# A change to a kernel

A Trainium2 kernel in raw Bass for eight cores. Each change is traced through the code before it is run; then its result is given, and at the end why.

## The inputs

From the reference program:

~~~python
D_MODEL = 2048
BATCH = 1
SEQ = 8192
DEPTH = 1
HEAD_DIM = 128
N_Q_HEADS = 8
N_KV_HEADS = 2
Q_PER_KV = N_Q_HEADS // N_KV_HEADS
Q_BLOCK = 128
GRID_W = 64
ROPE_THETA = 10000.0
ROPE_PAIRS = HEAD_DIM // 4
GMLP_GROUPS = 4
GMLP_GROUP_DIM = 128
GMLP_WIDTH = GMLP_GROUPS * GMLP_GROUP_DIM
CHUNK = 128
MEM_TOKENS = 256
N_MEM_HEADS = 4
MEM_WIDTH = N_MEM_HEADS * HEAD_DIM
N_BRANCHES = 3
D_FF = 4 * D_MODEL
EPS = 1e-6
ATTN_Q_W = N_Q_HEADS * HEAD_DIM
ATTN_KV_W = N_KV_HEADS * HEAD_DIM
SPLITS = [ATTN_Q_W, ATTN_KV_W, ATTN_KV_W, 2 * GMLP_WIDTH, MEM_WIDTH, N_BRANCHES * D_MODEL]
IN_W = sum(SPLITS)
SPLIT_IDX = list(np.cumsum(SPLITS)[:-1].tolist())
kernel_name = "hybrid_gated_attn_gmlp_memxattn_encoder"
def setup_inputs(seed: int = 0) -> dict:
    key = jax.random.key(seed)
    ks = jax.random.split(key, 24)
    f32 = jnp.float32
    def w(k, shape, fan_in, scale=1.0):
        return jax.random.normal(k, shape, f32) * (scale * fan_in ** -0.5)
    def gain(k, shape):
        return 1.0 + 0.02 * jax.random.normal(k, shape, f32)
    L = DEPTH
    return {
        "x": jax.random.normal(ks[0], (BATCH, SEQ, D_MODEL), f32),
        "mem": jax.random.normal(ks[1], (BATCH, MEM_TOKENS, D_MODEL), f32),
        "norm_mix": gain(ks[2], (L, D_MODEL)),
        "w_in": w(ks[3], (L, D_MODEL, IN_W), D_MODEL),
        "q_norm": gain(ks[4], (L, HEAD_DIM)),
        "k_norm": gain(ks[5], (L, HEAD_DIM)),
        "sgu_norm": gain(ks[6], (L, GMLP_WIDTH)),
        "w_spatial": w(ks[7], (L, GMLP_GROUPS, CHUNK, CHUNK), CHUNK),
        "b_spatial": 1.0 + 0.02 * jax.random.normal(ks[8], (L, GMLP_GROUPS, CHUNK), f32),
        "mem_norm": gain(ks[9], (L, D_MODEL)),
        "w_mem_kv": w(ks[10], (L, D_MODEL, 2 * MEM_WIDTH), D_MODEL),
        "mq_norm": gain(ks[11], (L, HEAD_DIM)),
        "mk_norm": gain(ks[12], (L, HEAD_DIM)),
        "w_attn_o": w(ks[13], (L, ATTN_Q_W, D_MODEL), ATTN_Q_W),
        "w_gmlp_o": w(ks[14], (L, GMLP_WIDTH, D_MODEL), GMLP_WIDTH),
        "w_mem_o": w(ks[15], (L, MEM_WIDTH, D_MODEL), MEM_WIDTH),
        "w_out": w(ks[16], (L, D_MODEL, D_MODEL), D_MODEL, 0.5),
        "norm_ffn": gain(ks[17], (L, D_MODEL)),
        "w_ffn_up": w(ks[18], (L, D_MODEL, D_FF), D_MODEL),
        "w_ffn_down": w(ks[19], (L, D_FF, D_MODEL), D_FF, 0.5),
    }
~~~

## The kernel

This version passes the check below. Parts that the changes do not touch are left out, as marked.

~~~python
import contextlib
import math
import numpy as np
import concourse.bass as bass
import concourse.mybir as mybir
from concourse.bass_utils import run_bass_kernel_spmd
F32 = mybir.dt.float32
BF16 = mybir.dt.bfloat16
AF = mybir.ActivationFunctionType
ALU = mybir.AluOpType
AX = mybir.AxisListType
NCORES = 8
S = 8192
D = 2048
TOK = S // NCORES
EPS = 1e-6
SCALE = 128.0 ** -0.5
ARENA_KB = 206.5
NT = 16
# ... lines 20 to 23 left out
    def wait_ge(self, sem, value):
        if value > self.passed.get(sem.name, 0):
            self.passed[sem.name] = value
            self.engine.wait_ge(sem, value)
class Steps:
# ... lines 29 to 31 left out
    def up(self):
        self.n += 1
        return self.sem
def build():
# ... lines 36 to 43 left out
    cos_q = din("cos_q", [128, 8, 128])
    sin_q = din("sin_q", [128, 8, 128])
    ident_d = din("ident", [128, 128])
# ... lines 47 to 55 left out
    wq_d = din("wq", [128, 16, 1024])
# ... lines 57 to 67 left out
    def B(off_kb, shape, dt):
        if off_kb >= 108:
            off_kb += 0.5
        isz = 4 if dt == F32 else 2
        n = int(np.prod(shape))
        off = int(off_kb * 1024)
        assert off % 4 == 0 and off + n * isz <= ARENA_KB * 1024
        a = arena[:, off // 2: off // 2 + n * isz // 2]
        if dt == F32:
            a = a.bitcast(F32)
        if len(shape) == 2:
            a = a.rearrange("p (a b) -> p a b", b=shape[1])
        elif len(shape) == 3:
            a = a.rearrange("p (a b c) -> p a b c", b=shape[1], c=shape[2])
        return a
    def bank(i, n=1):
        return psum[:, 512 * i:512 * (i + n)]
    def bank16(i):
        return psum[:, 512 * i:512 * (i + 1)].bitcast(BF16)
    sems = {}
    def sg(name):
        if name not in sems:
            sems[name] = st.enter_context(nc.semaphore(name))
        return sems[name]
    def bc(ap, shape):
        return ap.broadcast_to(shape)
    ident = B(0, [128], BF16)
# ... lines 95 to 104 left out
    g_mix = [gvec[:, c:c + 1] for c in range(16)]
    g_mem = [gvec[:, 16 + c:17 + c] for c in range(16)]
    g_ffn = [gvec[:, 32 + c:33 + c] for c in range(16)]
    g_q, g_k, g_mq, g_mk = (grow[:, i] for i in range(4))
    hT = B(12, [16, 1024], BF16)
    xres = B(12, [16, 1024], F32)
    KT = B(44, [2, 8192], BF16)
# ... lines 112 to 123 stand in the diff
    k_b = B(28, [4, 256], F32)
    sqs = [B(32, [8, 256], BF16), B(36, [8, 256], BF16)]
    krope = [B(40, [4, 256], BF16), B(42, [4, 256], BF16)]
# ... lines 127 to 130 left out
    epsq = [B(125.75, [4], F32), B(126, [4], F32)]
    tcol = B(127, [2, 64], F32)
    trow = [B(128, [2, 4, 64], F32), B(130, [2, 4, 64], F32)]
    r_bc = [B(134, [512], F32), B(136, [512], F32)]
# ... lines 135 to 158 stand in the diff
    NU = len(units)
    NS = 64 * NU
    NG = -(-NS // GS)
# ... lines 162 to 169 left out
    mem_ms, m_half = small[:, 8:10], small[:, 12:16]
    m_sq, m_qn = B(76, [512], F32), B(78, [512], F32)
# ... lines 172 to 178 stand in the diff
    vss, vrs = (B(70 + 0.25 * i, [8], F32) for i in range(2))
    vn = [B(71, [512], BF16), B(72, [512], BF16)]
# ... lines 181 to 201 left out
    ZVB = (0, 1, 4, 5)
    ysrc = [(attnT, 8, 48), (gmT, 4, 56), (memoT, 4, 60)]
# ... lines 204 to 210 stand in the diff
    f_u, f_c11 = B(202, [512], F32), B(204, [512], F32)
    f_c22, f_r = B(7, [512], F32), B(9, [512], F32)
# ... lines 213 to 220 left out
    for G_ in range(4):
        seq += [("up", f_up(L), L, i) for L in range(max(1, 4 * G_), 4 * G_ + 4) for i in range(2)]
# ... lines 223 to 265 left out
        return ap.rearrange("p (h d) -> p h d", d=128)
    def group(g):
# ... lines 268 to 273 stand in the diff
        return 16 * (H // 4 + (1 if H % 4 >= 2 else 0))
    def tensor_program(pe):
        w = Gate(pe)
        def mm(out, lhsT, rhs, start, stop):
            return pe.matmul(out, lhsT=lhsT, rhs=rhs, start=start, stop=stop)
        def tr(out, in_):
            return pe.transpose(out=out, in_=in_, identity=ident)
        def kv_mm(T, sub):
# ... lines 282 to 288 stand in the diff
        def stat_burst(T, j):
            if j == 2:
                w.wait_ge(sg("sq_dve"), T + 1)
            else:
# ... lines 293 to 298 stand in the diff
                    i = pe.matmul(psum[:, o:o + 1], lhsT=sqs[j % 2][:, k, 128 * s2:128 * s2 + 128], rhs=ones[:, 0:1],
                                  start=j == 0 and s2 == 0 and k == 0, stop=j % 2 == 1 and k == 7, skip_group_check=True)
# ... lines 301 to 307 stand in the diff
                       bc(sdt[T % 2][:, sub:sub + 1], [128, 128]), identF, True, True)
            i.then_inc(sg("stbc"), 1)
# ... lines 310 to 320 stand in the diff
            for hh in range(2):
                w.wait_ge(sg(f"d_x{hh}{q}"), 16)
                for c in range(4 * q, 4 * q + 4):
                    w.wait_ge(sg("wkv_g"), c + 1)
                    for sub in (2 * hh, 2 * hh + 1):
                        i = mm(bank(KVB[sub]), xs[hh][:, c, (sub % 2) * 128:(sub % 2) * 128 + 128], wkv_g[:, c], c == 0, c == 15)
                        if c == 15:
# ... lines 328 to 391 stand in the diff
            m.then_inc(sg("scores"), 1)
        def values(g, u):
            hk = units[u][0] // 4
# ... lines 395 to 401 stand in the diff
                    m = pe.matmul(psum[:, out_at(j):out_at(j) + 129], lhsT=pp[g % 4][:, i, j * 128:(j + 1) * 128],
                                  rhs=V[:, kt, 128 * hk:128 * hk + 129], start=(kt == 0 and j in (3, 0)), stop=kt == 63,
                                  skip_group_check=True)
# ... lines 405 to 413 stand in the diff
        for g in range(NG):
            if ahead <= g + NB and ahead < NG:
                scores(ahead)
                ahead += 1
            w.wait_ge(sg("exp"), g + 1)
            for k, u in enumerate(sorted({n // 64 for n in group(g)})):
                if k == 1 and ahead < NG:
                    scores(ahead)
# ... lines 422 to 803 left out
    def scalar_program(act):
        w = Gate(act)
        def ev(out, in_, func, **kw):
            return act.activation(out=out, in_=in_, func=func, **kw)
        def squares(T, j):
            H = 2 * T + j // 2
            if H < 2:
                w.wait_ge(sg(f"d_x{H}{2 * (j % 2)}"), 16)
                w.wait_ge(sg(f"d_x{H}{2 * (j % 2) + 1}"), 16)
            else:
                w.wait_ge(x_sem(H), x_val(H))
            w.wait_ge(sg("burst"), 4 * T + j - 1)
            ev(sqs[j % 2], xs[H % 4][:, 8 * (j % 2):8 * (j % 2) + 8], AF.Square).then_inc(sg("sq_act"), 1)
        def stat_root(T):
            w.wait_ge(sg("burst"), 4 * T + 4)
# ... lines 819 to 829 stand in the diff
            w.wait_ge(sg("kv_mm"), 4 * T + sub + 1)
            ev(kvK[T % 2][:, sub], psum[:, 512 * KVB[sub]:512 * KVB[sub] + 256], AF.Copy, scale=r)
            ev(V[:, T * 4 + sub].rearrange("p (a b) -> p a b", b=129)[:, :, 0:128],
               psum[:, 512 * KVB[sub] + 256:512 * KVB[sub] + 512].rearrange("p (a b) -> p a b", b=128), AF.Copy,
               scale=r).then_inc(sg("kv_out"), 1)
        def k_sq_half(T, i):
            hs = slice(2 * i, 2 * i + 2)
            w.wait_ge(sg("kv_out"), 4 * T + 2 * i + 2)
            w.wait_ge(sg("k_ss"), 2 * (T - 1) + i + 1)
            ev(k_sq[:, hs], kvK[T % 2][:, hs], AF.Square).then_inc(sg("k_sq"), 1)
# ... lines 840 to 883 stand in the diff
            w.wait_ge(sg("epsq"), tt // 4 + 1)
            ev(q_sd[b], q_ss[b], AF.Sqrt, scale=1.0 / 128.0,
               bias=epsq[tt // 4][:, tt % 4:tt % 4 + 1]).then_inc(sg("q_sd"), 1)
        def q_scale(tt):
            b = tt % 2
# ... lines 889 to 906 stand in the diff
            ev(pp[g % 4][:, 0:n], bank(GS * (g % NB), n).rearrange("p (a b) -> p a b", b=512), AF.Exp, scale=SCALE).then_inc(sg("exp"), 1)
        def nh_sq(n, b):
# ... lines 909 to 914 left out
            if n < 8:
                ev(m_sq, bank(b), AF.Square).then_inc(sg("nh_sq"), 1)
            else:
                ev(m_sq, bank(b), AF.Square, scale=mem_rs[:, n - 8:n - 7]).then_inc(sg("nh_sq"), 1)
        def zu_gelu(i):
            j, t = i // 2, i % 2
            w.wait_ge(sg("zu_mm"), i + 1)
            ev(uT[:, j, t * 512:(t + 1) * 512], bank(i % 2), AF.Gelu_apprx_tanh).then_inc(sg("gelu"), 1)
# ... lines 923 to 934 left out
        ev(vm[:, 0], bank(VMB[0]), AF.Copy, scale=mem_rs[:, 0:1]).then_inc(sg("vm_cp"), 1)
        zu_gelu(6)
        w.wait_ge(sg("mem_proj"), 4)
        ev(vm[:, 1], bank(VMB[1]), AF.Copy, scale=mem_rs[:, 1:2]).then_inc(sg("vm_cp"), 1)
        zu_gelu(7)
        def m_exp(u):
            w.wait_ge(sg("m_scores"), u + 1)
            ev(pm_[u], bank(MSB[u % 2], 2).rearrange("p (a b) -> p a b", b=512), AF.Exp, scale=SCALE * 128.0).then_inc(sg("m_exp"), 1)
        def zv_gelu(tt):
            w.wait_ge(sg("zv_mm"), tt + 1)
            ev(vg[tt], bank(ZVB[tt % 4]), AF.Gelu_apprx_tanh).then_inc(sg("gelu"), 1)
            w.wait_ge(sg("gelu"), 8 + tt + 1)
            ev(vsq, vg[tt], AF.Square, accum_out=vss[:, tt:tt + 1]).then_inc(sg("v_ss"), 1)
        def sigmoid(it, br):
# ... lines 949 to 951 left out
            ev(gs[it % 2][br], bank(n % 2), AF.Sigmoid).then_inc(sg("sig"), 1)
        for u in range(8):
            m_exp(u)
        for tt in range(8):
# ... lines 956 to 959 left out
        for p in range(NGP):
# ... lines 961 to 965 left out
            ev(g[0], bank(bb), AF.Sigmoid).then_inc(sg("sig"), 1)
# ... lines 967 to 972 left out
        for u in range(32):
# ... lines 974 to 977 left out
            if u == 18:
                w.wait_ge(sg("ssq"), 16)
                ev(r2a[0], bank(6), AF.Sqrt, scale=1.0 / D, bias=eps_col).then_inc(sg("r2a"), 1)
        w.wait_ge(sg("ssq"), 32)
        ev(r2a[1], bank(7), AF.Sqrt, scale=1.0 / D, bias=eps_col).then_inc(sg("r2a"), 1)
        for t in range(2):
            for jj in range(4):
# ... lines 985 to 987 left out
                ev(rsq[a % 2], bank(4 + jj % 2), AF.Relu).then_inc(sg("relu"), 1)
# ... lines 989 to 991 left out
                ev(hid[:, jj, t * 512:(t + 1) * 512], rsq[a % 2], AF.Square).then_inc(sg("hid"), 1)
        def square_to_hid(p, k, of):
# ... lines 994 to 998 left out
            ev(hid[:, j, t * 512:(t + 1) * 512], of, AF.Square).then_inc(sg("hid"), 1)
        def ffn_u(p):
# ... lines 1001 to 1005 left out
            ev(f_u, bank(UPB[p % 2][1]), AF.Copy).then_inc(sg("fu1"), 1)
        for p in range(NSEQ):
# ... lines 1008 to 1015 left out
            ev(f_r, bank(bb), AF.Relu).then_inc(sg("c21"), 1)
# ... lines 1017 to 1020 left out
            ev(f_r, bank(ba), AF.Relu).then_inc(sg("c12"), 1)
# ... lines 1022 to 1024 left out
            ev(f_c11, f_c11, AF.Relu).then_inc(sg("r11"), 1)
# ... lines 1026 to 1028 left out
            ev(f_c22, f_c22, AF.Relu).then_inc(sg("r22"), 1)
            w.wait_ge(sg("r22"), n + 1)
            square_to_hid(p, 3, f_c22)
    def vector_program(dve):
        w = Gate(dve)
        step = Steps(sg("dve_step"))
        def tt_(out, in0, in1, op):
            return dve.tensor_tensor(out=out, in0=in0, in1=in1, op=op)
        def own():
            w.wait_ge(step.sem, step.n)
# ... lines 1039 to 1045 stand in the diff
            for c in range(4 * q, 4 * q + 4):
                dve.tensor_scalar(out=wkv_g[:, c], in0=wkv_f[q][:, c % 4], scalar1=g_mix[c], scalar2=None,
                                  op0=ALU.mult).then_inc(sg("wkv_g"), 1)
        def square2(T):
            H = 2 * T + 1
            if H < 2:
                w.wait_ge(sg(f"d_x{H}0"), 16)
                w.wait_ge(sg(f"d_x{H}1"), 16)
            else:
                w.wait_ge(x_sem(H), x_val(H))
            w.wait_ge(sg("burst"), 4 * T + 1)
            src = xs[H % 4][:, 0:8]
            tt_(sqs[0], src, src, ALU.mult).then_inc(sg("sq_dve"), 1)
        def stat_recip(T):
            w.wait_ge(sg("rt_sd"), T + 1)
            dve.reciprocal(out=rtok[T % 2], in_=sdt[T % 2]).then_inc(sg("rtok"), 1)
        def k_sum(T, i):
            w.wait_ge(sg("k_sq"), 2 * T + i + 1)
            src = k_sq[:, 2 * i:2 * i + 2].rearrange("p g (h d) -> p (g h) d", d=128)
            dve.reduce_sum(out=k_ss[:, 4 * i:4 * i + 4], in_=src, axis=AX.X).then_inc(sg("k_ss"), 1)
# ... lines 1066 to 1071 left out
        def k_rope_a(T):
            src = kvK[T % 2]
            w.wait_ge(sg("k_sd"), T + 1)
            dve.reciprocal(out=k_rs, in_=k_sd).then_inc(step.up(), 1)
            own()
            for i in range(2):
                tt_(gh(k_qn[:, 2 * i:2 * i + 2]), gh(src[:, 2 * i:2 * i + 2]),
                    bc(k_rs[:, 4 * i:4 * i + 4].unsqueeze(2), [128, 4, 128]), ALU.mult).then_inc(step.up(), 1)
            own()
            w.wait_ge(sg("d_ktab"), 32)
            for i in range(2):
                qn = gh(k_qn[:, 2 * i:2 * i + 2])
                tt_(qn, qn, bc(g_k.unsqueeze(1), [128, 4, 128]), ALU.mult).then_inc(step.up(), 1)
            own()
            w.wait_ge(sg("d_ktab"), 32)
            w.wait_ge(sg(f"d_tr{T % 2}"), 16 * (T // 2 + 1))
            for r in range(2):
                for f in range(2):
                    lo, of = 64 * f + 32 * r, 64 * f + 32 * (1 - r)
                    tt_(g4(k_b)[:, :, :, lo:lo + 32], g4(k_qn)[:, :, :, of:of + 32], k_tab(T, 1, f, 32 * r, 32),
                        ALU.mult).then_inc(step.up(), 1)
        def k_rope_b(T):
            own()
            for f in range(2):
                q = g4(k_qn)[:, :, :, 64 * f:64 * f + 64]
                tt_(q, q, k_tab(T, 0, f, 0, 64), ALU.mult).then_inc(step.up(), 1)
            own()
            w.wait_ge(sg("k_tr"), T - 1)
            for i in range(2):
                hs = slice(2 * i, 2 * i + 2)
                o = tt_(krope[T % 2][:, hs], k_qn[:, hs], k_b[:, hs], ALU.add)
            o.then_inc(sg("krope"), 1)
# ... lines 1104 to 1143 stand in the diff
        r5 = lambda ap: ap.rearrange("p (h f r i) -> p h f r i", f=2, r=2, i=32)
        def q_rope(tt):
            b = tt % 2
            qn, b_ = qsc[b][1], qsc[b][2]
            w.wait_ge(sg("q_scl"), tt + 1)
            own()
            for r in range(2):
                tab = bc(tq[1][:, tt].rearrange("p (f r i) -> p f r i", f=2, r=2, i=32)[:, :, r, :].unsqueeze(1), [128, 8, 2, 32])
                tt_(r5(b_)[:, :, :, r, :], r5(qn)[:, :, :, 1 - r, :], tab, ALU.mult).then_inc(step.up(), 1)
            own()
# ... lines 1154 to 1176 stand in the diff
            w.wait_ge(sg(f"d_xo{n % 2}"), 16 * (n // 2 + 1))
            own()
            dve.scalar_tensor_tensor(out=hT[:, 2 * q + c, t * 512:(t + 1) * 512], in0=xo[q % 2][:, c], scalar=g_mix[2 * q + c],
                                     in1=r_bc[t], op0=ALU.mult, op1=ALU.mult).then_inc(sg("h"), 1)
# ... lines 1181 to 1187 left out
        def out_norm(u):
# ... lines 1189 to 1191 left out
            dve.reciprocal(out=o_rec[u % 2], in_=o_raw[u % 2][:, :, den]).then_inc(step.up(), 1)
            own()
            tt_(o_tok.rearrange("p (t h) d -> p t h d", h=8)[:, 4 * qt:4 * qt + 4, h], o_raw[u % 2][:, :, lo:lo + 128],
                bc(o_rec[u % 2].unsqueeze(2), [128, 4, 128]), ALU.mult).then_inc(sg("o_done"), 1)
        def mem_squares(mt):
            w.wait_ge(sg("d_mem"), 16 * (mt + 1))
            own()
            tt_(memN_sq, memN, memN, ALU.mult).then_inc(sg("mem_sq"), 1)
            w.wait_ge(sg("mem_sq"), mt + 1)
            dve.reduce_sum(out=mem_ss[:, mt:mt + 1], in_=memN_sq, axis=AX.X).then_inc(step.up(), 1)
        def mem_root():
            own()
            dve.tensor_scalar(out=mem_ms, in0=mem_ss, scalar1=1.0 / D, scalar2=None, op0=ALU.mult).then_inc(sg("mem_ms"), 1)
        def mem_gain(half):
            w.wait_ge(sg("d_mem"), 16 * (half + 3))
# ... lines 1207 to 1213 stand in the diff
        w.wait_ge(sg("exp"), 1)
        for u in range(NU):
# ... lines 1216 to 1232 left out
        def nh_apply(n, b, gain, out):
            w.wait_ge(sg("nh_rs"), n + 1)
            if n >= 8:
                dve.tensor_scalar(out=m_rs, in0=m_rs, scalar1=mem_rs[:, n - 8:n - 7], scalar2=None, op0=ALU.mult).then_inc(step.up(), 1)
# ... lines 1237 to 1252 left out
        def p3_copy(tt):
            w.wait_ge(sg("p3_tr"), tt + 1)
            dve.tensor_copy(out=qmT[:, :, tt * 128:(tt + 1) * 128],
                            in_=bank16(3 + tt % 2)[:, 0:512].rearrange("p (h j) -> p h j", j=128)).then_inc(sg("qm_cp"), 1)
        def k_mem_copy(mt):
            w.wait_ge(sg("km_tr"), mt + 1)
            dve.tensor_copy(out=kmT[:, :, mt * 128:(mt + 1) * 128],
                            in_=bank16(3 + mt)[:, 0:512].rearrange("p (h m) -> p h m", m=128)).then_inc(sg("km_cp"), 1)
        def o_copy(tt):
            w.wait_ge(sg("o_tr"), tt + 1)
            dve.tensor_copy(out=attnT[:, :, tt * 128:(tt + 1) * 128],
                            in_=bank16(OTB[tt % 2]).rearrange("p (h j) -> p h j", j=128)).then_inc(sg("at_cp"), 1)
# ... lines 1265 to 1643 left out
    def gpsimd_program(pool):
        w = Gate(pool)
        def load(out, in_, sem):
            pool.dma_start(out=out, in_=in_).then_inc(sem, 16)
        def x_load(H):
            if H >= 4:
                T, half = divmod(H - 4, 2)
                w.wait_ge(sg("kv_mm"), 4 * T + 2 * half + 2)
# ... lines 1652 to 1657 stand in the diff
            w.wait_ge(sg("nh_out"), n)
            pool.tensor_scalar(out=m_ss, in0=m_ss, scalar1=128.0 * EPS, scalar2=None, op0=ALU.add).then_inc(sg("p_eps"), 1)
            w.wait_ge(sg("p_eps"), n + 2)
            pool.tensor_tensor(out=m_rs, in0=m_ss, in1=m_half, op=ALU.pow).then_inc(sg("nh_rs"), 1)
        def v_power(lo, hi):
            w.wait_ge(sg("v_ss"), hi)
            pool.tensor_scalar(out=vss[:, lo:hi], in0=vss[:, lo:hi], scalar1=512.0 * EPS, scalar2=None, op0=ALU.add).then_inc(sg("p_eps"), 1)
            w.wait_ge(sg("p_eps"), 11 + hi // 4)
            pool.tensor_tensor(out=vrs[:, lo:hi], in0=vss[:, lo:hi], in1=m_half, op=ALU.pow).then_inc(sg("v_rs"), 1)
        def ring_load(n):
# ... lines 1668 to 1674 left out
            elif m < OUT0:
                if m < 2:
                    w.wait_ge(sg("br_mm"), 6 * (m + 1))
                elif m % 2 == 0:
# ... lines 1679 to 1684 left out
                    w.wait_ge(sg("mix"), 8)
            load(ring_of(n).rearrange("p (a b) c -> p a (b c)", b=4), ring_src(n), ring_sem(n))
# ... lines 1687 to 1698 stand in the diff
        load(wsT, wsT_d, sg("d_wsT"))
        w.wait_ge(sg("scores"), (12 * 64 - 1) // GS + 1)
        load(wmkv[:, 0:8], wmkv_d[:, 0:8, :], sg("d_wmkv"))
        w.wait_ge(sg("mem_ms"), 1)
        pool.tensor_scalar(out=mem_ms, in0=mem_ms, scalar1=EPS, scalar2=None, op0=ALU.add).then_inc(sg("p_eps"), 1)
        w.wait_ge(sg("p_eps"), 1)
        pool.tensor_tensor(out=mem_rs, in0=mem_ms, in1=m_half[:, 0:2], op=ALU.pow).then_inc(sg("mem_rs"), 1)
        w.wait_ge(sg("scores"), NG)
        load(wmkv[:, 8:16], wmkv_d[:, 8:16, :], sg("d_wmkv"))
# ... lines 1708 to 1734 left out
    def sync_program(sp):
        w = Gate(sp)
        def load(out, in_, sem):
            sp.dma_start(out=out, in_=in_).then_inc(sem, 16)
        def t_load(T):
            w.wait_ge(sg("krope"), T - 1)
            load(trow[T % 2], trow_d[T], sg(f"d_tr{T % 2}"))
        def xo_load(n):
            w.wait_ge(sg("h"), 2 * (n - 1))
            load(xo[n % 2], xT_own[n // 8][:, 2 * (n % 8):2 * (n % 8) + 2, :], sg(f"d_xo{n % 2}"))
        load(gvec, gvec_d, sg("d_gvec"))
        for q in range(4):
            load(wkv_f[q], wkv_d[:, 4 * q:4 * q + 4, :], sg(f"d_wkv{q}"))
        load(identF, ident_d, sg("d_identF"))
# ... lines 1749 to 1765 stand in the diff
        w.wait_ge(sg("krope"), NT)
# ... lines 1767 to 1769 left out
        load(memN, memN_d[0], sg("d_mem"))
        w.wait_ge(sg("mem_sq"), 1)
        load(memN, memN_d[1], sg("d_mem"))
        w.wait_ge(sg("mem_sq"), 2)
        load(memT, memT_d[:, 0:8], sg("d_mem"))
        w.wait_ge(sg("memn"), 8)
        load(memT, memT_d[:, 8:16], sg("d_mem"))
# ... lines 1777 to 1852 left out
def _prep_inputs(inputs):
# ... lines 1854 to 1872 left out
    for c in range(16):
        cs = slice(c * 128, (c + 1) * 128)
# ... lines 1875 to 1890 left out
    shared = dict(
        tcol=tcol,
        ident=np.eye(128, dtype=np.float32),
# ... lines 1894 to 1908 left out
    in_maps = []
# ... lines 1910 to 1916 stand in the diff
        m["cos_q"] = tq(cos)
        m["sin_q"] = tq(sinS)
# ... lines 1919 to 1932 left out
~~~

## The check

Each version is built for the chip and then run in the instruction-level simulator with its race detector on. The run must end, and the outputs must be finite and agree with the reference within bounds. A version can fail by a data race, a semaphore race, a deadlock, NaN or inf, wrong values, a read of memory that it has not written, or a refusal by the build. The simulator fills memory that was never written with NaN and refuses most reads of bytes that still belong to an earlier tile.

## Change 1, to the kernel above

~~~diff
--- before.py
+++ after.py
@@ -112,12 +112,12 @@
     V = B(76, [64, 258], BF16)
     mergedT = B(76, [16, 1024], BF16)
     h2T = B(76, [16, 1024], BF16)
-    QT = B(108, [8, 1024], BF16)
+    QT = B(172, [8, 1024], BF16)
     attnT = QT
     memoT = B(124, [4, 1024], BF16)
     gmT = B(132, [4, 1024], BF16)
     hid = B(108, [16, 1024], BF16)
-    ring = [B(140 + 16 * i, [16, 512], BF16) for i in range(3)]
+    ring = [B(o, [16, 512], BF16) for o in (140, 156, 108)]
     kvK = [B(12, [4, 256], F32), B(16, [4, 256], F32)]
     k_sq = B(20, [4, 256], F32)
     k_qn = B(24, [4, 256], F32)
@@ -135,24 +135,25 @@
     identF = B(138, [128], F32)
     gsw = B(138.5, [128], F32)
     xs = [B(140 + 8 * i, [16, 256], BF16) for i in range(4)]
-    wq_g = B(172, [16, 1024], BF16)
+    wq_g = [B(o, [1024], BF16) for o in [46 + 2 * i for i in range(7)] + [62 + 2 * i for i in range(7)] + [104.25, 106.25]]
     wkv_f = [B(172 + 8 * i, [4, 512], F32) for i in range(4)]
-    wq_f = [B(3, [1, 1024], F32), B(7, [1, 1024], F32)]
+    wq_f = [B(80.25 + 4 * i, [1, 1024], F32) for i in range(3)]
     tq = [B(3, [8, 128], F32), B(7, [8, 128], F32)]
     KVB = [2, 3, 6, 7]
-    wq_at = [2 + (12 * c) // 16 for c in range(16)]
-    QB = [2, 6, 0]
-    qsc = [[B(12, [1024], F32), B(20, [1024], F32), B(28, [1024], F32)],
-           [B(16, [1024], F32), B(24, [1024], F32), B(32, [1024], F32)]]
+    WQ1 = 11
+    QB = [4, 2, 6, 4, 4, 2, 6, 4]
+    QTB = [0, 0, 0, 0, 0, 1, 4, 5]
+    qsc = [[B(188, [1024], F32), B(192, [1024], F32), B(196, [1024], F32)],
+           [B(200, [1024], F32), B(96.25, [1024], F32), B(100.25, [1024], F32)]]
     q_ss, q_sd, q_rs = ([B(132 + 0.5 * k, [8], F32), B(132.25 + 0.5 * k, [8], F32)] for k in range(3))
-    qrope = [B(40, [1024], BF16), B(42, [1024], BF16)]
+    qrope = [B(92.25, [1024], BF16), B(94.25, [1024], BF16)]
     wqm = B(140, [16, 512], BF16)
     wzu = B(156, [16, 512], BF16)
     wzv = B(140, [16, 512], BF16)
     xo = [B(124, [2, 512], F32), B(128, [2, 512], F32)]
     GS, NB = 3, 2
     pp = [B(188 + GS * i, [GS, 512], BF16) for i in range(4)]
-    o_tok = B(172, [64, 128], BF16)
+    o_tok = B(108, [64, 128], BF16)
     o_raw = [B(200 + 2.25 * i, [4, 129], F32) for i in range(2)]
     o_rec = [B(204.5 + 0.25 * i, [4], F32) for i in range(2)]
     units = [(h, qt) for qt in range(2) for h in range(8)]
@@ -172,7 +173,7 @@
     m_ss, m_rs = B(80, [4], F32), B(80.5, [4], F32)
     qmn = [B(81, [512], BF16), B(82, [512], BF16)]
     vg = [B(76 + 2 * i, [512], F32) for i in range(8)]
-    pm_ = [B(172 + 2 * i, [2, 512], BF16) for i in range(8)]
+    pm_ = [B(108 + 2 * i, [2, 512], BF16) for i in range(8)]
     on = [B(64 + i, [512], BF16) for i in range(2)]
     lr = [B(66 + 0.25 * i, [4], F32) for i in range(2)]
     vsq = B(68, [512], F32)
@@ -204,7 +205,7 @@
     sq2 = [B(124 + i, [512], BF16) for i in range(4)]
     r2a = [B(128, [512], F32), B(130, [512], F32)]
     r2b = [B(132, [512], F32), B(134, [512], F32)]
-    wo4 = B(108, [16, 512], BF16)
+    wo4 = B(172, [16, 512], BF16)
     fring = [ring[0], ring[1]]
     b_sum = [B(172 + 8 * i, [8, 512], BF16) for i in range(3)]
     a_sum = [[B(o + 2 * i, [8, 128], BF16) for i in range(3)] for o in (196, 1)]
@@ -268,6 +269,8 @@
         return range(GS * g, min(GS * (g + 1), NS))
     def out_at(j):
         return 512 * 6 + 129 * j if j < 3 else 512 * 7
+    def k_bank(T):
+        return 1 if T < 2 else 4 + T % 2
     def x_sem(H):
         return sg(f"d_xs{H % 4}")
     def x_val(H):
@@ -282,7 +285,10 @@
             H = 2 * T + sub // 2
             o = (sub % 2) * 128
             w.wait_ge(x_sem(H), x_val(H)) if H >= 2 else None
-            w.wait_ge(sg("kv_out"), 4 * (T - 1) + sub + 1)
+            if T > 2:
+                w.wait_ge(sg("kv_out"), 4 * (T - 1) + sub + 1)
+            else:
+                w.wait_ge(sg("q_scl"), (2, 6)[T - 1] + sub // 2)
             for c in range(16):
                 i = mm(bank(KVB[sub]), xs[H % 4][:, c, o:o + 128], wkv_g[:, c], c == 0, c == 15)
             i.then_inc(sg("kv_mm"), 1)
@@ -293,6 +299,12 @@
                 w.wait_ge(sg("sq_act"), 3 * T + (1, 2, 0, 3)[j])
             if j == 0:
                 w.wait_ge(sg("rt_sd"), T - 1)
+                if T == 1:
+                    w.wait_ge(sg("k_cp"), 1)
+                if T == 2:
+                    w.wait_ge(sg("q_cp"), 5)
+                if T == 3:
+                    w.wait_ge(sg("q_cp"), 6)
             for s2 in range(2):
                 o = 512 * (T % 2) + 2 * (j // 2) + s2
                 for k in range(8):
@@ -301,7 +313,7 @@
             i.then_inc(sg("burst"), 1)
         def stat_row(T):
             w.wait_ge(sg("rt_sd"), T + 1)
-            w.wait_ge(sg("epsq"), T - (NT - 2) + 1)
+            w.wait_ge(sg("epsq"), T + 1)
             w.wait_ge(sg("d_identF"), 16)
             for sub in range(4):
                 i = mm(psum[:, 512 * (T % 2) + sub * 128:512 * (T % 2) + (sub + 1) * 128],
@@ -310,11 +322,17 @@
         def k_tr(T):
             w.wait_ge(sg("krope"), T + 1)
             w.wait_ge(sg("d_ident"), 16)
+            if T == 1:
+                w.wait_ge(sg("rbc_sd"), 2)
+            if T == 2:
+                w.wait_ge(sg("q_cp"), 7)
+            if T == 3:
+                w.wait_ge(sg("q_cp"), 8)
             w.wait_ge(sg("k_cp"), T - 1)
             for sub in range(4):
                 for h in range(2):
                     j = sub * 2 + h
-                    i = tr(bank16(4 + T % 2)[:, j * 128:(j + 1) * 128], krope[T % 2][:, sub, h * 128:(h + 1) * 128])
+                    i = tr(bank16(k_bank(T))[:, j * 128:(j + 1) * 128], krope[T % 2][:, sub, h * 128:(h + 1) * 128])
             i.then_inc(sg("k_tr"), 1)
         w.wait_ge(sg("const"), 2)
         for q in range(4):
@@ -328,64 +346,100 @@
                             i.then_inc(sg("kv_mm"), 1)
         for j in range(4):
             stat_burst(0, j)
-        for T in range(NT):
+        def q_part(tt, cs):
+            H = tt // 2
+            o = (tt % 2) * 128
+            b = QB[tt]
+            if tt in (1, 2):
+                w.wait_ge(sg("kv_out"), 2 * tt)
+            if tt in (3, 4, 7):
+                w.wait_ge(sg("q_scl"), {3: 1, 4: 4, 7: 5}[tt])
+            if tt in (5, 6):
+                w.wait_ge(sg("kv_out"), 4 + 2 * (tt - 4))
+            for c in cs:
+                w.wait_ge(sg("wq_g"), c + 1)
+                for half in range(2):
+                    i = mm(bank(b + half), xs[H % 4][:, c, o:o + 128], wq_g[c][:, half * 512:(half + 1) * 512],
+                           c == 0, c == 15)
+            if cs[-1] == 15:
+                i.then_inc(sg("q_mm"), 1)
+        def q_tr(tt):
+            w.wait_ge(sg("q_rope"), tt + 1)
+            if tt == 0:
+                w.wait_ge(sg("rbc_sd"), 1)
+            if tt == 5:
+                w.wait_ge(sg("rbc_sd"), 2)
+                w.wait_ge(sg("k_cp"), 2)
+            if tt >= 6:
+                w.wait_ge(sg("q_scl"), 8)
+            w.wait_ge(sg("q_cp"), tt)
+            for h in range(8):
+                i = tr(bank16(QTB[tt])[:, h * 128:(h + 1) * 128], qrope[tt % 2][:, h * 128:(h + 1) * 128])
+            i.then_inc(sg("q_tr"), 1)
+        def q_mm(tt):
+            q_part(tt, range(16))
+        stat_row(0)
+        for tt in range(3):
+            q_part(tt, range(WQ1))
+        for tt in range(3):
+            q_part(tt, range(WQ1, 16))
+        q_mm(3)
+        k_tr(0)
+        kv_mm(1, 0)
+        kv_mm(1, 1)
+        q_tr(0)
+        stat_burst(1, 0)
+        stat_burst(1, 1)
+        kv_mm(1, 2)
+        kv_mm(1, 3)
+        q_tr(1)
+        stat_burst(1, 2)
+        stat_burst(1, 3)
+        q_mm(4)
+        q_tr(2)
+        stat_row(1)
+        q_mm(5)
+        q_tr(3)
+        q_mm(6)
+        k_tr(1)
+        q_tr(4)
+        q_mm(7)
+        q_tr(5)
+        stat_burst(2, 0)
+        stat_burst(2, 1)
+        for T in range(2, NT):
             nxt = T + 1 < NT
-            if T > 0:
-                kv_mm(T, 0)
-                stat_burst(T, 2)
-                kv_mm(T, 1)
-                stat_burst(T, 3)
-                kv_mm(T, 2)
-                if T >= NT - 2:
-                    stat_row(T)
+            kv_mm(T, 0)
+            stat_burst(T, 2)
+            kv_mm(T, 1)
+            stat_burst(T, 3)
+            if T == 2:
+                q_tr(6)
+            kv_mm(T, 2)
             if nxt:
                 stat_burst(T + 1, 0)
-            if T > 0:
-                kv_mm(T, 3)
+            kv_mm(T, 3)
+            if T == 2:
+                q_tr(7)
             if nxt:
                 stat_burst(T + 1, 1)
-            if T > 0:
+            if T > 2:
                 k_tr(T - 1)
-        def q_mm(tt):
-            H = 2 * (NT - 2) + tt // 2
-            o = (tt % 2) * 128
-            w.wait_ge(sg("wq_g"), 16)
-            if tt < 3:
-                w.wait_ge(sg("kv_out"), 64)
-                w.wait_ge(sg("rbc_sd"), 2)
-            else:
-                w.wait_ge(sg("q_scl"), tt - 2)
-            for half in range(2):
-                for c in range(16):
-                    i = mm(bank(QB[tt % 3] + half), xs[H % 4][:, c, o:o + 128], wq_g[:, c, half * 512:(half + 1) * 512],
-                           c == 0, c == 15)
-            i.then_inc(sg("q_mm"), 1)
-        def q_tr(tt):
-            w.wait_ge(sg("q_rope"), tt + 1)
-            w.wait_ge(sg("k_cp"), NT)
-            w.wait_ge(sg("q_cp"), tt - 1)
-            for h in range(8):
-                i = tr(bank16(4 + tt % 2)[:, h * 128:(h + 1) * 128], qrope[tt % 2][:, h * 128:(h + 1) * 128])
-            i.then_inc(sg("q_tr"), 1)
-        q_mm(0)
-        q_mm(1)
-        k_tr(NT - 1)
-        for tt in range(8):
-            if tt + 2 < 8:
-                q_mm(tt + 2)
-            if 1 <= tt < 7:
-                q_tr(tt - 1)
-        LATE_Q = next(g for g in range(6, 12) if g % NB == NB - 1)
+        LATE_K = 11
         def scores(g):
-            if g < NB:
-                w.wait_ge(sg("q_scl"), 7)
-                w.wait_ge(sg("q_cp"), 4 if GS * (g + 1) <= 4 else 7)
+            if g == 0:
+                w.wait_ge(sg("rt_sd"), NT)
+                w.wait_ge(sg("kv_out"), 4 * NT - 3)
+                w.wait_ge(sg("q_cp"), 8)
+            elif g == 1:
+                w.wait_ge(sg("kv_out"), 4 * NT - 2)
+                w.wait_ge(sg("k_cp"), NT - 1)
             else:
                 w.wait_ge(sg("exp"), g - NB + 1)
-            if g == LATE_Q:
-                q_tr(7)
-                w.wait_ge(sg("q_cp"), 8)
-            w.wait_ge(sg("k_cp"), NT)
+            if g == LATE_K:
+                k_tr(NT - 1)
+                w.wait_ge(sg("k_cp"), NT)
+            w.wait_ge(sg("k_cp"), min(NT - 1, GS * (g + 1) // 4 + 1))
             for i, n in enumerate(group(g)):
                 (h, qt), kt = units[n // 64], n % 64
                 m = mm(bank(GS * (g % NB) + i), KT[:, h // 4, kt * 128:(kt + 1) * 128], QT[:, h, qt * 512:(qt + 1) * 512], True, True)
@@ -395,7 +449,7 @@
             mine = [(i, n % 64) for i, n in enumerate(group(g)) if n // 64 == u]
             for j in (3, 0, 1, 2):
                 if u == 0 and mine[0][1] == 0:
-                    w.wait_ge(sg("q_scl"), 8)
+                    w.wait_ge(sg("kv_out"), 4 * NT)
                 if mine[0][1] == 0:
                     w.wait_ge(sg("o_raw"), 2 * (u - 1) + (1 if j == 3 else 2))
                 for i, kt in mine:
@@ -405,9 +459,7 @@
                 if mine[-1][1] == 63 and j in (3, 2):
                     m.then_inc(sg("av"), 1)
             return m
-        scores(0)
-        q_tr(6)
-        for g in range(1, NB):
+        for g in range(NB):
             scores(g)
         w.wait_ge(sg("const"), 4)
         ahead = NB
@@ -819,11 +871,11 @@
             w.wait_ge(sg("const"), 1)
             ss = psum[:, 512 * (T % 2):512 * (T % 2) + 4]
             ev(sdt[T % 2], ss, AF.Sqrt, scale=1.0 / D, bias=eps_col).then_inc(sg("rt_sd"), 1)
-            if T >= NT - 2:
-                ev(epsq[T - (NT - 2)], ss, AF.Copy, scale=EPS / D, bias=EPS * EPS).then_inc(sg("epsq"), 1)
+            if T < 2:
+                ev(epsq[T], ss, AF.Copy, scale=EPS / D, bias=EPS * EPS).then_inc(sg("epsq"), 1)
         def stat_bc(T):
-            w.wait_ge(sg("stbc"), T - (NT - 2) + 1)
-            ev(r_bc[T - (NT - 2)], bank(T % 2), AF.Copy).then_inc(sg("rbc_sd"), 1)
+            w.wait_ge(sg("stbc"), T + 1)
+            ev(r_bc[T], bank(T % 2), AF.Copy).then_inc(sg("rbc_sd"), 1)
         def kv_evac(T, sub):
             r = rtok[T % 2][:, sub:sub + 1]
             w.wait_ge(sg("rtok"), T + 1)
@@ -840,44 +892,11 @@
         def k_sqrt(T):
             w.wait_ge(sg("k_ss"), 2 * T + 2)
             ev(k_sd, k_ss, AF.Sqrt, scale=1.0 / 128.0, bias=eps_col).then_inc(sg("k_sd"), 1)
-        squares(0, 0)
-        squares(0, 1)
-        squares(0, 3)
-        stat_root(0)
-        for T in range(NT):
-            nxt = T + 1 < NT
-            if T > 0:
-                kv_evac(T - 1, 3)
-                k_sq_half(T - 1, 1)
-                squares(T, 3)
-                k_sqrt(T - 1)
-                if nxt:
-                    squares(T + 1, 0)
-                stat_root(T)
-                if nxt:
-                    squares(T + 1, 1)
-            else:
-                squares(1, 0)
-                squares(1, 1)
-            kv_evac(T, 0)
-            kv_evac(T, 1)
-            k_sq_half(T, 0)
-            kv_evac(T, 2)
-            if T >= NT - 2:
-                stat_bc(T)
-            if T == 14:
-                w.wait_ge(sg("d_ktab"), 32)
-                for blk, of in ((0, 1), (1, 0), (2, 3), (3, 2)):
-                    i = ev(gsw[:, blk * 32:(blk + 1) * 32], g_q[:, of * 32:(of + 1) * 32], AF.Copy)
-                i.then_inc(sg("gsw"), 1)
-        kv_evac(NT - 1, 3)
-        k_sq_half(NT - 1, 1)
-        k_sqrt(NT - 1)
         def q_sq(tt):
             b = tt % 2
             w.wait_ge(sg("q_mm"), tt + 1)
             w.wait_ge(sg("q_ss"), tt)
-            ev(qsc[b][0], bank(QB[tt % 3], 2), AF.Square).then_inc(sg("q_sq"), 1)
+            ev(qsc[b][0], bank(QB[tt], 2), AF.Square).then_inc(sg("q_sq"), 1)
         def q_root(tt):
             b = tt % 2
             w.wait_ge(sg("q_ss"), tt + 1)
@@ -889,18 +908,63 @@
             w.wait_ge(sg("q_rs"), tt + 1)
             w.wait_ge(sg("q_rope"), tt - 1)
             for h in range(8):
-                o = 512 * QB[tt % 3] + h * 128
+                o = 512 * QB[tt] + h * 128
                 i = ev(qsc[b][1][:, h * 128:(h + 1) * 128], psum[:, o:o + 128], AF.Copy, scale=q_rs[b][:, h:h + 1])
             i.then_inc(sg("q_scl"), 1)
-        q_sq(0)
-        q_root(0)
-        w.wait_ge(sg("krope"), NT)
-        q_scale(0)
-        for tt in range(7):
-            q_sq(tt + 1)
-            q_root(tt + 1)
-            q_scale(tt + 1)
-        w.wait_ge(sg("q_mm"), 8)
+        def q_chain(tt):
+            q_sq(tt)
+            q_root(tt)
+            q_scale(tt)
+        squares(0, 0)
+        squares(0, 1)
+        squares(0, 3)
+        for T in range(2):
+            stat_root(T)
+            kv_evac(T, 0)
+            kv_evac(T, 1)
+            k_sq_half(T, 0)
+            kv_evac(T, 2)
+            kv_evac(T, 3)
+            k_sq_half(T, 1)
+            stat_bc(T)
+            k_sqrt(T)
+            if T == 0:
+                w.wait_ge(sg("d_ktab"), 32)
+                for blk, of in ((0, 1), (1, 0), (2, 3), (3, 2)):
+                    i = ev(gsw[:, blk * 32:(blk + 1) * 32], g_q[:, of * 32:(of + 1) * 32], AF.Copy)
+                i.then_inc(sg("gsw"), 1)
+                for tt in range(3):
+                    q_chain(tt)
+                squares(1, 0)
+                squares(1, 1)
+                q_chain(3)
+                squares(1, 3)
+        q_chain(4)
+        q_chain(5)
+        q_chain(6)
+        squares(2, 0)
+        squares(2, 1)
+        q_chain(7)
+        for T in range(2, NT):
+            nxt = T + 1 < NT
+            if T > 2:
+                kv_evac(T - 1, 3)
+                k_sq_half(T - 1, 1)
+            squares(T, 3)
+            if T > 2:
+                k_sqrt(T - 1)
+            if nxt:
+                squares(T + 1, 0)
+            stat_root(T)
+            if nxt:
+                squares(T + 1, 1)
+            kv_evac(T, 0)
+            kv_evac(T, 1)
+            k_sq_half(T, 0)
+            kv_evac(T, 2)
+        kv_evac(NT - 1, 3)
+        k_sq_half(NT - 1, 1)
+        k_sqrt(NT - 1)
         for g in range(NG):
             n = len(group(g))
             w.wait_ge(sg("scores"), g + 1)
@@ -1039,7 +1103,6 @@
         dve.memset(eps_col, EPS).then_inc(sg("const"), 1)
         dve.memset(ones, 1.0).then_inc(sg("const"), 1)
         dve.memset(m_half, -0.5).then_inc(sg("const"), 1)
-        dve.memset(V[:, :, 128:129], 1.0).then_inc(sg("const"), 1)
         w.wait_ge(sg("d_gvec"), 16)
         for q in range(4):
             w.wait_ge(sg(f"d_wkv{q}"), 16)
@@ -1104,40 +1167,21 @@
         def k_copy(T):
             w.wait_ge(sg("k_tr"), T + 1)
             dve.tensor_copy(out=KT[:, :, T * 512:(T + 1) * 512].rearrange("p h (s j) -> p h s j", j=128),
-                            in_=bank16(4 + T % 2).rearrange("p (s h j) -> p h s j", h=2, j=128)).then_inc(sg("k_cp"), 1)
-        square2(0)
-        stat_recip(0)
-        for T in range(NT):
-            nxt = T + 1 < NT
-            if T > 0:
-                k_sum(T - 1, 1)
-                k_rope_a(T - 1)
-                stat_recip(T)
-                k_rope_b(T - 1)
-            k_sum(T, 0)
-            if nxt:
-                square2(T + 1)
-            for c in range(16):
-                if wq_at[c] == T:
-                    w.wait_ge(sg(f"d_wqf{c % 2}"), 16 * (c // 2 + 1))
-                    dve.tensor_scalar(out=wq_g[:, c], in0=wq_f[c % 2][:, 0], scalar1=g_mix[c], scalar2=None,
-                                      op0=ALU.mult).then_inc(sg("wq_g"), 1)
-            if T > 0:
-                k_copy(T - 1)
-            if T == 15:
-                w.wait_ge(sg("d_qtab"), 32)
-                w.wait_ge(sg("d_qtab"), 32)
-                w.wait_ge(sg("gsw"), 1)
-                tt_(tq[0], tq[0], bc(g_q.unsqueeze(1), [128, 8, 128]), ALU.mult).then_inc(step.up(), 1)
-                tt_(tq[1], tq[1], bc(gsw.unsqueeze(1), [128, 8, 128]), ALU.mult).then_inc(step.up(), 1)
-        k_sum(NT - 1, 1)
-        k_rope_a(NT - 1)
-        k_rope_b(NT - 1)
+                            in_=bank16(k_bank(T)).rearrange("p (s h j) -> p h s j", h=2, j=128)).then_inc(sg("k_cp"), 1)
+        def wq_scale(cs):
+            for c in cs:
+                w.wait_ge(sg(f"d_wqf{c % 3}"), 16 * (c // 3 + 1))
+                dve.tensor_scalar(out=wq_g[c], in0=wq_f[c % 3][:, 0], scalar1=g_mix[c], scalar2=None,
+                                  op0=ALU.mult).then_inc(sg("wq_g"), 1)
+        def q_tables():
+            w.wait_ge(sg("d_qtab"), 32)
+            w.wait_ge(sg("d_ktab"), 32)
+            w.wait_ge(sg("gsw"), 1)
+            tt_(tq[0], tq[0], bc(g_q.unsqueeze(1), [128, 8, 128]), ALU.mult).then_inc(step.up(), 1)
+            tt_(tq[1], tq[1], bc(gsw.unsqueeze(1), [128, 8, 128]), ALU.mult).then_inc(step.up(), 1)
         def q_sum(tt):
             b = tt % 2
             w.wait_ge(sg("q_sq"), tt + 1)
-            if tt == 0:
-                w.wait_ge(sg("stbc"), 2)
             dve.reduce_sum(out=q_ss[b], in_=heads(qsc[b][0]), axis=AX.X).then_inc(sg("q_ss"), 1)
             w.wait_ge(sg("q_sd"), tt + 1)
             dve.reciprocal(out=q_rs[b], in_=q_sd[b]).then_inc(sg("q_rs"), 1)
@@ -1154,23 +1198,77 @@
             tt_(heads(qn), heads(qn), bc(tq[0][:, tt].unsqueeze(1), [128, 8, 128]), ALU.mult).then_inc(step.up(), 1)
             own()
             w.wait_ge(sg("q_tr"), tt - 1)
-            if tt < 2:
-                w.wait_ge(sg("k_tr"), NT - 1 + tt)
             tt_(qrope[b], qn, b_, ALU.add).then_inc(sg("q_rope"), 1)
         def q_copy(tt):
             w.wait_ge(sg("q_tr"), tt + 1)
             dve.tensor_copy(out=QT[:, :, tt * 128:(tt + 1) * 128],
-                            in_=bank16(4 + tt % 2).rearrange("p (h j) -> p h j", j=128)).then_inc(sg("q_cp"), 1)
+                            in_=bank16(QTB[tt]).rearrange("p (h j) -> p h j", j=128)).then_inc(sg("q_cp"), 1)
+        square2(0)
+        wq_scale(range(0, 5))
+        stat_recip(0)
+        wq_scale(range(5, 8))
+        k_sum(0, 0)
+        wq_scale(range(8, 10))
+        k_sum(0, 1)
+        wq_scale(range(10, 12))
+        k_rope_a(0)
+        wq_scale(range(12, 14))
+        k_rope_b(0)
+        wq_scale(range(14, 16))
         q_sum(0)
-        k_copy(NT - 1)
-        for tt in range(8):
-            if tt + 1 < 8:
-                q_sum(tt + 1)
-            if tt == 7:
+        q_tables()
+        q_sum(1)
+        q_rope(0)
+        q_sum(2)
+        k_copy(0)
+        q_rope(1)
+        q_sum(3)
+        q_copy(0)
+        square2(1)
+        q_rope(2)
+        q_copy(1)
+        stat_recip(1)
+        q_rope(3)
+        q_sum(4)
+        q_copy(2)
+        k_sum(1, 0)
+        k_sum(1, 1)
+        k_rope_a(1)
+        q_sum(5)
+        q_copy(3)
+        q_rope(4)
+        k_rope_b(1)
+        q_sum(6)
+        q_rope(5)
+        k_copy(1)
+        q_copy(4)
+        q_sum(7)
+        q_copy(5)
+        q_rope(6)
+        square2(2)
+        q_rope(7)
+        for T in range(2, NT):
+            nxt = T + 1 < NT
+            if T > 2:
+                k_sum(T - 1, 1)
+                k_rope_a(T - 1)
+            stat_recip(T)
+            if T > 2:
+                k_rope_b(T - 1)
+            else:
                 q_copy(6)
-            q_rope(tt)
-            if 1 <= tt < 7:
-                q_copy(tt - 1)
+            k_sum(T, 0)
+            if nxt:
+                square2(T + 1)
+            if T > 2:
+                k_copy(T - 1)
+            else:
+                q_copy(7)
+                w.wait_ge(sg("q_mm"), 8)
+                dve.memset(V[:, :, 128:129], 1.0).then_inc(sg("const"), 1)
+        k_sum(NT - 1, 1)
+        k_rope_a(NT - 1)
+        k_rope_b(NT - 1)
         def h_step(i):
             t, q, c = i // 16, (i // 2) % 8, i % 2
             n = i // 2
@@ -1207,7 +1305,7 @@
             for c in range(8):
                 dve.tensor_scalar(out=memn[:, 8 * half + c], in0=memT[:, c], scalar1=g_mem[8 * half + c], scalar2=None,
                                   op0=ALU.mult).then_inc(sg("memn"), 1)
-        q_copy(7)
+        k_copy(NT - 1)
         w.wait_ge(sg("rbc_sd"), 2)
         for o in range(2):
             dve.reciprocal(out=r_bc[o], in_=r_bc[o]).then_inc(step.up(), 1)
@@ -1652,6 +1750,10 @@
                 w.wait_ge(sg("sq_act"), 3 * T + 2 + half)
                 if half == 1:
                     w.wait_ge(sg("sq_dve"), T + 1)
+                if T < 2:
+                    w.wait_ge(sg("q_mm"), 2 * (H - 4) + 2)
+            else:
+                w.wait_ge(sg("wq_g"), 8)
             load(xs[H % 4], xT_all[H], x_sem(H))
         def nh_power(n):
             w.wait_ge(sg("nh_ss"), n + 1)
@@ -1687,12 +1789,12 @@
         for q in range(4):
             for hh in range(2):
                 load(xs[hh][:, 4 * q:4 * q + 4], xT_all[hh][:, 4 * q:4 * q + 4, :], sg(f"d_x{hh}{q}"))
+        load(ident, ident_d, sg("d_ident"))
         x_load(2)
         x_load(3)
-        load(ident, ident_d, sg("d_ident"))
         for H in range(4, 2 * NT):
             x_load(H)
-        w.wait_ge(sg("q_mm"), 8)
+        w.wait_ge(sg("kv_mm"), 4 * NT)
         load(wqm, wqm_d, sg("d_wqm"))
         load(wzu, wzu_d, sg("d_wzu"))
         w.wait_ge(sg("q_rope"), 8)
@@ -1749,17 +1851,13 @@
         load(tcol, tcol_d, sg("d_ktab"))
         load(grow, grow_d, sg("d_ktab"))
         t_load(0)
-        for T in range(NT):
-            for c in range(16):
-                if wq_at[c] == T:
-                    w.wait_ge(sg("wq_g"), c - 1)
-                    load(wq_f[c % 2], wq_d[:, c:c + 1, :], sg(f"d_wqf{c % 2}"))
-            if T + 1 < NT:
-                t_load(T + 1)
-            if T == 14:
-                w.wait_ge(sg("wq_g"), 16)
-                load(tq[0], cos_q, sg("d_qtab"))
-                load(tq[1], sin_q, sg("d_qtab"))
+        for c in range(16):
+            w.wait_ge(sg("wq_g"), c - 2)
+            load(wq_f[c % 3], wq_d[:, c:c + 1, :], sg(f"d_wqf{c % 3}"))
+        load(tq[0], cos_q, sg("d_qtab"))
+        load(tq[1], sin_q, sg("d_qtab"))
+        for T in range(1, NT):
+            t_load(T)
         w.wait_ge(sg("q_rope"), 8)
         load(sgu, sgu_d, sg("d_vtab"))
         load(bsp, bsp_d, sg("d_vtab"))
@@ -1910,7 +2008,7 @@
     for i in range(NCORES):
         m = dict(shared)
         m["xT_own"] = np.ascontiguousarray(xT_all[2 * i:2 * i + 2])
-        order = [t for t in range(16) if t // 2 != i] + [2 * i, 2 * i + 1]
+        order = [2 * i, 2 * i + 1] + [t for t in range(16) if t // 2 != i]
         m["trow"] = np.ascontiguousarray(trow[order])
         m["xT_all"] = np.ascontiguousarray(xH[[2 * t + k for t in order for k in range(2)]])
         tq = lambda t: np.ascontiguousarray(t[i * TOK:(i + 1) * TOK].reshape(8, 128, 128).transpose(1, 0, 2))
~~~

### Trace

**Step 1. Hunks in order.**
- Buffers: QT/attnT move from 108 to 172. Ring slot 2 moves to 108. `wq_g` becomes sixteen 2 KB pieces (46–60, 62–76, 104.25, 106.25). `wq_f` has three buffers at 80.25. `qsc`, `qrope`, `o_tok`, `pm_` and `wo4` move. New `QB`, `QTB`, `WQ1`.
- Helpers and PE: `k_bank`. `kv_mm` waits on `q_scl` for T=1,2. `stat_burst` and `k_tr` gain waits. `q_part`, `q_tr` and a new hand-written order for T=0..2. `scores` with `LATE_K = 11`.
- ScalarE: `epsq`/`stat_bc` move to T<2. A new order: loop `range(2)`, then `q_chain(4..7)`, then T=2...
- VectorE: the memset of V's ones moves later. `wq_scale` and `q_tables` are new. New hand-written order.
- GpSimd: extra waits in `x_load`; `wqm` load waits on `kv_mm` 64.
- Sync: `wq_f` loads by thirds, `tq` earlier.
- Host: own tiles first in `order`.

**Step 2. Do the new buffers inside KT and V get overwritten while live?** KT for T=0,1 covers 44–46 and 60–62, so `wq_g` from 46 and 62 stays clear. V for T=0,1 has eight rows of 516 bytes, 4128 in all, ending at 80.03, below 80.25. The memset of V's column crosses `qrope`, `qsc[1]` and `wq_g[14..15]`. It follows `q_copy(7)`, which waits `q_tr` 8, and `w.wait_ge(sg("q_mm"), 8)`. `k_copy(2)`, which writes over `wq_g[0]`, comes later on VectorE. No overlap in time here.

**Step 3. `wq_f` rotation.** Load c waits `wq_g` at c−2; buffer c%3 was last used by c−3, whose scale makes the count c−2. For c=3 the wait is 1, for c=15 it is 13. The semaphore `d_wqf{c%3}` reaches 16·(c//3+1). The rotation is right.

**Step 4. PSUM banks on the opening PE path.**
- `q_part(0)` uses 4,5. `q_part(1)` uses 2,3 after `kv_out` 2, and `q_part(2)` 6,7 after `kv_out` 4.
- `q_mm(3)` reuses 4,5 after `q_scl` 1.
- `kv_mm(1,0)` reuses bank 2 after `q_scl` 2, and sub 2 reuses bank 6 after `q_scl` 3.
- `k_tr(0)` uses bank 1, and `stat_burst(1,0)` waits `k_cp` 1.
- `q_tr(0)` uses bank 0 after `rbc_sd` 1.

Each reuse follows its reader's increment.

**Step 5. Can the three hand-written orders meet their waits for T=0?** ScalarE does squares (0,0), (0,1), (0,3), `stat_root(0)`, the four evacuations, `k_sq_half`, `stat_bc(0)`, `k_sqrt(0)`. The last needs `k_ss` 2. VectorE does `k_sum(0, 0)` and `k_sum(0, 1)` before `k_rope_a(0)`, with only `wq_scale` calls between, which wait on DMA alone. PE has issued `stat_row(0)` straight after the bursts, so `stbc` reaches 1. T=0 goes through.

**Step 6. The q chains 0..3.** `q_sum(0)` needs `q_sq` 1, given after all sixteen `wq_g`. `q_scale(2)` needs `q_rope` 1, and `q_rope(0)` stands before `q_sum(2)` on VectorE. `k_copy(0)` needs `k_tr` 1, which PE issues after `q_mm(3)`. `q_sum(3)` needs `q_sq` 4; ScalarE reaches `q_chain(3)` after squares(1,0),(1,1), whose burst waits are 3 and 4, met in T=0. `q_copy(0)`, `square2(1)`, `q_rope(2)`, `q_copy(1)` follow; the PE order supplies `q_tr` 1, burst 5 and `q_tr` 2. `stat_recip(1)` needs `rt_sd` 2: squares(1,3) has burst 6, then bursts (1,2) and (1,3) run, so burst is 8 and `stat_root(1)` runs. VectorE reaches `q_rope(3)` with `q_scl` 4 and `q_tr` 2 met. Progress to this point is complete.

**Step 7. What does VectorE wait for next, and who gives it?** The printed order is `q_rope(3)`, `q_sum(4)`, `q_copy(2)`, `k_sum(1, 0)`, `k_sum(1, 1)`. `q_sum(4)` begins with `w.wait_ge(sg("q_sq"), tt + 1)`, so `q_sq` 5. The increments of `q_sq` stand in ScalarE's `q_sq`, one per `q_chain`. Chains 0..3 give 4; the fifth is `q_chain(4)`.

ScalarE at T=1: the four `kv_evac(1, ·)` need `rtok` 2, given by `stat_recip(1)`. `k_sq_half(1,0)` needs `k_ss` 1 and `k_sq_half(1,1)` needs 2, both met by T=0. `stat_bc(1)` needs `stbc` 2. PE reaches `stat_row(1)` through `q_mm(4)` (`q_scl` 4) and `q_tr(2)` (`q_rope` 3, `q_cp` 2), all met. Then the loop body ends with `k_sqrt(T)`, T=1: `w.wait_ge(sg("k_ss"), 2 * T + 2)`, so `k_ss` 4.

`k_ss` is incremented in `k_sum`, once a call. VectorE has done `k_sum(0,0)` and `k_sum(0,1)`: the count is 2. The third and fourth are `k_sum(1, 0)` and `k_sum(1, 1)`, which stand behind `q_sum(4)`. `q_chain(4)` stands after the `for T in range(2)` loop, behind `k_sqrt(1)`.

So ScalarE at `k_sqrt(1)` waits for VectorE's `k_sum(1,1)`, and VectorE at `q_sum(4)` waits for ScalarE's `q_sq(4)`.

**Step 8. Does anything break the cycle?** The waits are in the engines' own programs, and the Trainium skill's PSUM page states that the ScalarE and VectorE queues are strict FIFO, so neither runs its later instruction ahead. `Gate.wait_ge` drops only a wait already passed at that value; `k_ss` had at most 2 and `q_sq` at most 4 before. PE cannot help: it increments neither semaphore in the printed code, and it stops at `q_tr(3)` for `q_cp` 3, which is behind `q_sum(4)`, or earlier. The cycle is independent of timing.

**Step 9. Remaining places, briefly.** `scores(0)` covers banks 0–2 by `rt_sd` 16, `kv_out` 61 and `q_cp` 8; `scores(1)` covers 3–5 by `kv_out` 62 and `k_cp` 15. `k_tr(15)` uses bank 5 in group 11, after exp 10, and `k_cp` 16 is awaited before the scores write it. The exchange of 108 and 172 under `wo4`, `b_sum`, `hid` and ring slot 2 depends on lines left out; nothing is claimed there. `x_load` gives `q_mm` 2, 4, 6, 8 for H=4..7, matching the tiles that each slot serves.

**Step 10. Weighing.** No race or uninitialised read was found on the path before the stop. The cycle of step 7 is met on every schedule, at the fifth q tile, long before any output. The forecast is a hang: ScalarE held at `k_ss` 4, VectorE at `q_sq` 5.

Verdict before the run: it deadlocks (chance of passing: 3 in 100).

### Result

The version deadlocked.

~~~text
DeadlockException: Deadlock detected!
simulate(): machine quiescent with 5 timeline(s) still parked — deadlock:
  Core 0: ACT waits for DVE, DVE waits for ACT.
  Core 0: ACT is stuck at I-16399 (EventSemaphore, just before kernel.py:859): k_ss (Sem204) is 2 and must be >= 4. DVE I-18834 (TensorReduce, kernel.py:1128) would add 1, but comes 7 instructions after I-18827, where DVE is stuck; 29 more instructions would add to it.
  Core 0: DVE is stuck at I-18827 (EventSemaphore, just before kernel.py:1185): q_sq (Sem210) is 4 and must be >= 5. ACT I-16402 (Activation, kernel.py:859) would add 1, but comes 3 instructions after I-16399, where ACT is stuck; 3 more instructions would add to it.
  Core 0: PL is stuck at I-22472 (EventSemaphore, just before kernel.py:1745): q_mm (Sem120) is 6 and must be >= 8. PE I-648 (Matmult, kernel.py:281) would add 1, but comes 41 instructions after I-607, where PE is stuck; 1 more instruction would add to it.
  Core 0: SP is stuck at I-22780 (EventSemaphore, just before kernel.py:1840): krope (Sem122) is 1 and must be >= 2. DVE I-18869 (TensorTensor, kernel.py:1100) would add 1, but comes 42 instructions after I-18827, where DVE is stuck; 14 more instructions would add to it.
  Core 0: PE is stuck at I-607 (EventSemaphore, just before kernel.py:283): q_cp (Sem129) is 2 and must be >= 3. DVE I-18832 (TensorCopy, kernel.py:1204) would add 1, but comes 5 instructions after I-18827, where DVE is stuck; 5 more instructions would add to it.
~~~

## Trying a fix

Step 7 of the trace found this cycle: ACT at `k_ss` 2 of 4 is `k_sqrt(1)`, and DVE at `q_sq` 4 of 5 is `q_sum(4)`. Moving `q_sum(4)` behind `k_sum(1, 1)` releases ACT first; PL, SP and PE only wait behind these two.

~~~diff
--- before.py
+++ after.py
@@ -1230,8 +1230,8 @@
         stat_recip(1)
         q_rope(3)
-        q_sum(4)
         q_copy(2)
         k_sum(1, 0)
         k_sum(1, 1)
+        q_sum(4)
         k_rope_a(1)
         q_sum(5)
~~~

`q_copy(2)` needs only `q_tr` 3, and the two sums need `k_sq` 3 and 4, all given before `k_sqrt(1)`. `k_ss` then reaches 4 and `q_chain(4)` gives `q_sq` 5. The counts for tiles 5 to 7 and T=2 can also be met in the printed orders. No buffer moves with the patch. What remains is a hidden overlap of the moved buffers with left-out lines, such as those using ring slot 2, `wo4` and `pm_`. Chance of passing: 77 in 100.

The patched version passed the check.

The pass confirms that the cycle between `k_sqrt(1)` and `q_sum(4)` was the fault. It also bears out the forecast that the later counts can be met, and the feared overlap under left-out lines did not show, though the patched version was not run on a chip. The patch cures the fault by moving one call, with no wait added or loosened. It gives up no part of the change, and no other printed place needs the same repair.

## Why change 1 failed

Two in-order programs deadlock when each stands at a wait for a count that the other gives only after its own wait. The rule comes from the code's waits and the PSUM page, which calls the ScalarE and VectorE queues strict FIFO.

Before the change, `k_sqrt(NT - 1)` preceded the first `q_sq` on ScalarE and `k_sum(NT - 1, 1)` preceded `q_sum(0)` on VectorE, so these two waits closed no cycle.

A chip would hang too (not run).

The trace in hindsight. The forecast of a hang was right, and steps 7 and 8 decided it. Two further points hold against the printed material: PE's stop at `q_tr(3)` is the I-607 of the message, and `x_load` gives `q_mm` 2, 4, 6, 8 for H=4..7. Step 9 declined to judge `wo4`, `b_sum` and `hid`, whose users are not all printed. No second fault stood behind the cycle: the pass of the patched version clears the remaining changed lines in the simulator alone.

To carry over. When two chains are interleaved by hand on two in-order engines, write both engines' calls side by side and check that wherever one waits for the other's count, the calls giving that count do not sit behind a wait for a count that the first engine gives only after its own wait.
